# A change to a kernel

A Trainium2 kernel in raw Bass. Each change is traced through the code before it is run; then its result is given, and at the end why.

## The inputs

From the reference program:

~~~python
D_MODEL = 1024
BATCH = 1
SEQ = 512
DEPTH = 1
HEAD_DIM = 64
ATTN_HEADS = 8
ATTN_W = ATTN_HEADS * HEAD_DIM
CONV_W = 256
MEM_HEADS = 4
MEM_W = MEM_HEADS * HEAD_DIM
MIX_W = ATTN_W + CONV_W + MEM_W
N_MEM = 256
DILATED_PATTERNS = ((128, 1), (512, 4), (2048, 16))
ROPE_THETA = 500000.0
ROT_DIM = HEAD_DIM // 4
CONV_K = 31
FFN_CONV_K = 3
D_FF = 2816
IN_COLS = 3 * ATTN_W + 2 * CONV_W + MEM_W
SPLITS = (ATTN_W, 2 * ATTN_W, 3 * ATTN_W, 3 * ATTN_W + 2 * CONV_W)
NORM_EPS = 1e-6
NEG_INF = -1e30
DEPTH_2 = 2
FOX_HEADS = 8
NSA_HEADS = 8
NSA_KV_HEADS = 2
NSA_GROUP = NSA_HEADS // NSA_KV_HEADS
CMP_BLOCK = 32
CMP_STRIDE = 16
CMP_HIDDEN = 4 * HEAD_DIM
SEL_BLOCK = 64
SEL_TOPK = 16
WINDOW = 512
Q_BLOCK = 128
ROPE_DIM = HEAD_DIM // 4
D_FF_2 = 4 * D_MODEL
RMS_EPS = 1e-6
FORGET_BIAS_INIT = 3.0
FORCE_SCORE = 1e6
NEG_BIG = -1e30
FOX_W = FOX_HEADS * HEAD_DIM
NSA_W = NSA_HEADS * HEAD_DIM
KV_W = NSA_KV_HEADS * HEAD_DIM
D_IN = sum(SPLITS_2)
def setup_inputs(seed=0):
    out = dict(first_inputs(seed))
    for name, value in second_inputs(seed + 1).items():
        if name != "x":
            out[name + "_2"] = value
    return out
def setup_inputs(seed=0):
    import zlib
    import numpy as np
    out = dict(_drawn_inputs(seed))
    spreads = {}
    factors = {'mix_norm_g': 6.98,
     'mem_norm_g': 8.0,
     'q_norm_g': 8.0,
     'k_norm_g': 8.0,
     'mq_norm_g': 8.0,
     'mk_norm_g': 8.0,
     'conv_dw_b': 4.167,
     'conv_ln_g': 6.126,
     'conv_ln_b': 7.287,
     'ffn_norm_g': 3.717,
     'ffn_dw_b': 3.722,
     'norm_mix_2': 7.44,
     'b_forget_2': 5.378,
     'cmp_pos_2': 8.0,
     'cmp_b1_2': 8.0,
     'cmp_b2_2': 8.0,
     'norm_mlp_2': 3.831,
     'norm_final_2': 2.867}
    for name, (base, spread) in spreads.items():
        noise = np.random.default_rng([zlib.crc32(name.encode()), seed]).standard_normal(out[name].shape)
        drawn = base * np.exp(spread * noise) if base else spread * noise
        out[name] = __import__('jax').numpy.asarray(drawn.astype(out[name].dtype))
    for name, factor in factors.items():
        out[name] = (out[name] * factor).astype(out[name].dtype)
    return out
~~~

## The kernel

This version passes the check below. Parts that the changes do not touch are left out, as marked.

~~~python
import numpy as np
import concourse.bass as bass
from concourse import mybir
from contextlib import ExitStack
P = 128
S = 512
D = 1024
DC = D // P
HD = 64
NMEM = 256
CONV_K, CONV_W = 31, 256
HALO = CONV_K // 2
FF1, FF2 = 2816, 4096
LAYERS = 2
CMP_LEN, CMP_STEP = 32, 16
NCMP = (S - CMP_LEN) // CMP_STEP + 1
EPS = 1e-6
BIG = 1e30
TT = S // P
RING = 3
SINES_AT = 7
B_IN1, B_OUT1, B_UP1, B_DOWN1 = 0, 22, 30, 74
DOWN1_BLOCKS = 3
B_L = B_DOWN1 + DC * DOWN1_BLOCKS
# ... lines 25 to 28 left out
IN2, TURNS, GATES, BOTH, OUT2, UPDOWN = 0, 7, 31, 47, 55, 63
LAYER_BLOCKS = UPDOWN + 64
# ... lines 31 to 38 left out
PAR, _at = {}, 0
for _n, _w in _PAR:
    PAR[_n] = (_at, _w)
    _at += _w
NPAR = _at
WAKE = 18
EARLY = PAR["ffn_g"][0]
def build(nc, xT, memT, positions, wstream, params, fconst, bconst, lncount, trig2, out):
# ... lines 47 to 50 left out
    with ctx:
        KIB = 1024
        base = 16512
        def at(name, shape, dtype, offset):
            return nc.alloc_sbuf_tensor_at(name, [P, *shape], dtype, offset=base + offset)
        def sem(name):
# ... lines 57 to 62 stand in the diff
        hn_lo = at("hn_lo", [DC, S], f32r, 68 * KIB)
        R = 84 * KIB
        T = R + 88 * KIB
        q1 = at("q1", [4, S], f32, R)
        k1 = at("k1", [4, S], f32, R + 8 * KIB)
        v1 = at("v1", [TT, 512], f32, R + 24 * KIB)
# ... lines 69 to 108 left out
        fgs = at("fgs", [S], f32, R + 53 * KIB + 128)
# ... lines 110 to 120 left out
        cs2 = at("cs2", [2, S], f32, R + 82 * KIB)
# ... lines 122 to 138 left out
        prow = at("prow", [4, S], f32, T)
        pT = at("pT", [4, S], f32, T + 8 * KIB)
        pT2 = at("pT2", [4, S], f32, R + 16 * KIB)
        yrow = at("yrow", [4, S], f32, T)
        yout = at("yout", [DC, S], f32, 52 * KIB)
# ... lines 144 to 151 stand in the diff
        zero = at("zero", [1], f32, Q + 32 + 1024 + 512)
        cols = at("cols", [4, 64], f32, Q + 32)
        cmpc = at("cmpc", [4, TT, 8], f32, Q + 32 + 1024)
        rs = at("rs", [S], f32, Q + 64 + 1024 + 512)
        csc = at("csc", [2, 32], f32, Q + 64 + 1024 + 512 + 2048)
        assert base + Q + 64 + 1024 + 512 + 2048 + 256 <= nc.sbuf_usable_end
# ... lines 158 to 163 stand in the diff
        headsel = bc[:, 5 * P + 4 * 248:].rearrange("p (h n) -> p h n", h=8)
        def pcol(name, i=0, n=1):
            a = PAR[name][0] + i
            return par[:, a:a + n]
        ps = [ctx.enter_context(nc.psum_tensor(f"bank{i}", [P, S], f32)) for i in range(8)]
        w_loaded = [sem(f"w_loaded{i}") for i in range(RING)]
        wake_set, zero_set, w_rounded, w_split, blocks_done = sem("wake_set"), sem("zero_set"), sem("w_rounded"), sem("w_split"), sem("blocks_done")
        x_loaded = [sem(f"x_loaded{n}") for n in range(4)]
        mem_loaded, par_loaded, mask_loaded, pos_loaded, lnc_loaded = (
            sem(n) for n in ("mem_loaded", "par_loaded", "mask_loaded", "pos_loaded", "lnc_loaded"))
        norm_sq, norm_sum, norm_rt, norm_hi, norm_lo = (
            sem(n) for n in ("norm_sq", "norm_sum", "norm_rt", "norm_hi", "norm_lo"))
        par_early, fc_loaded, norm_cols = sem("par_early"), sem("fc_loaded"), sem("norm_cols")
        norm_acc, norm_ri, norm_row = sem("norm_acc"), sem("norm_ri"), sem("norm_row")
        csc_kept, trig_scaled = sem("csc_kept"), sem("trig_scaled")
        rope_split, rot_rounded = sem("rope_split"), sem("rot_rounded")
        rs_kept, rs_applied, rope_in, gated = sem("rs_kept"), sem("rs_applied"), sem("rope_in"), sem("gated")
        act_took, dve_took, dve_chain, act_chain = (
            sem(n) for n in ("act_took", "dve_took", "dve_chain", "act_chain"))
# ... lines 183 to 189 left out
        scored, row_min, row_exp, row_sum, p_scaled, p_turned, p_kept, pv_done = (
            sem(n) for n in ("scored", "row_min", "row_exp", "row_sum", "p_scaled", "p_turned", "p_kept",
# ... lines 192 to 194 left out
        ln_ri, ln_row = sem("ln_ri"), sem("ln_row")
# ... lines 196 to 199 left out
        fg_turned, fg_abs, fg_exp, fg_log, fg_cum, fg_parts = (
            sem(n) for n in ("fg_turned", "fg_abs", "fg_exp", "fg_log", "fg_cum", "fg_parts"))
# ... lines 202 to 208 left out
        trig2_loaded, out_full, out_stored = sem("trig2_loaded"), sem("out_full"), sem("out_stored")
        tiles, taken = [], {"act": 0, "dve": 0, "w1": 0}
# ... lines 211 to 214 left out
        def tile(kind, i, block, n, bank=None):
# ... lines 216 to 234 left out
        LIN = []
# ... lines 236 to 256 left out
        def took(t):
            return {"act": act_took, "dve": dve_took, "w1": w1_took}[tiles[t][5]], tiles[t][6]
# ... lines 259 to 268 left out
        NORM_AFTER = {2: OUT1, 3: DN1, 4: LIN[0]["out"], 5: LIN[0]["down1"], 6: LIN[1]["out"], 7: LIN[1]["down1"]}
# ... lines 270 to 272 left out
        NORM_G = {0: "mix_g", 1: "mem_g", 2: "ffn_g", 3: "norm_mix0", 4: "norm_mlp0", 5: "norm_mix1",
# ... lines 274 to 277 left out
        UN = [(k, p + 4 * r, t) for p in range(4) for both in ((0, 3), (1, 2)) for k in ("sel", "win")
              for t in both for r in range(2)]
        units, FIRST = list(U1), {"b1": 0}
# ... lines 281 to 286 left out
        def width(u):
            kind, _, t = units[u][:3]
            return S if kind == "b1" else NMEM if kind == "mem" else P * (t + 1)
# ... lines 290 to 309 left out
        def group_output(u):
            _, h, t = units[u][:3]
            t2 = units[u + 2][2]
            both, row = ((ya_hi, ya_lo), h // 2) if units[u][0] == "fox" else ((yn_hi, yn_lo), h % 4)
            return [y[:, row, :].rearrange("p (t n) -> p t n", n=P)[:, t:t2 + 1:t2 - t, :] for y in both]
        def turned(u):
            return pT2 if units[u][0] == "fox" and (u - FIRST["fox", units[u][3]]) // 4 % 2 else pT
        def values_read(j):
            if units[j][0] == "sel":
                return pv_sel, sum(1 for v in range(0, j + 1, 4) if units[v][0] == "sel")
            return pv_done, outputs_before(j) + 1
        def outputs_before(u):
            pairs = sum(1 for v in range(0, u, 2) if units[v][0] in ("b1", "mem"))
# ... lines 323 to 328 stand in the diff
            sp.dma_start(w_raw[:, 0, :], wstream[0]).then_inc(w_loaded[0], 16)
            for n in range(4):
                sp.dma_start(x[:, 2 * n:2 * n + 2, :], xT[:, 2 * n:2 * n + 2, :]).then_inc(x_loaded[n], 16)
            for s in range(1, RING):
                sp.dma_start(w_raw[:, s, :], wstream[s]).then_inc(w_loaded[s], 16)
            sp.dma_start(mem_x[:, :, :], memT).then_inc(mem_loaded, 16)
            def load(slot, b, unsplit_before=False):
                if unsplit_before:
                    sp.wait_ge(blocks_done, b + (1 - RING))
                else:
                    sp.wait_ge(w_split, b + (1 - RING))
                sp.dma_start(w_raw[:, slot, :], wstream[b]).then_inc(w_loaded[slot], 16)
# ... lines 341 to 348 left out
            for n, (b0, b1) in enumerate(RUNS):
                b0 = max(b0, SINES_AT)
# ... lines 351 to 368 left out
        def _(pool):
            def split(slot, loads, b, first=False):
                pool.wait_ge(w_loaded[slot], loads * 16)
                if not first:
                    pool.wait_ge(blocks_done, b + (1 - RING))
                nc.gpsimd.tensor_tensor(w_hi[:, slot, :], w_raw[:, slot, :], zeros,
                                        ALU.add).then_inc(w_rounded, 1)
                pool.wait_ge(w_rounded, b + 1)
                nc.gpsimd.tensor_tensor(w_lo[:, slot, :], w_raw[:, slot, :], w_hi[:, slot, :].bitcast(f32),
                                        ALU.subtract).then_inc(w_split, 1)
# ... lines 379 to 381 left out
            zeros = bass.AP(zero[:, :].tensor, zero[:, :].offset, [zero[:, :].ap[0], [0, 1024]])
            pool.wait_ge(zero_set, 1)
            for s in range(RING):
                split(s, 1, s, first=True)
            def split_run(b0, b1):
                with pool.Fori(0, (b1 - b0) // RING) as turn:
                    for j in range(RING):
# ... lines 389 to 396 stand in the diff
                            slot, loads = (b1 + j) % RING, turn * 2 + ((b1 + j) // RING + 1)
                            if j in (0, 3):
                                pool.wait_ge(w_loaded[slot], loads * 16)
                                pool.wait_ge(w_split, turn * 6 + (b1 + j))
                                pool.sem_inc(w_rounded, 1)
                                pool.sem_inc(w_split, 1)
                            else:
                                split(slot, loads, turn * 6 + (b1 + j))
        @block.tensor
        def _(pe):
            last_on_bank = {}
            def linear(t, hi, lo, cols_, chunks, ready=None, first_chunk=0, last=True, base=0, part=None):
                kind, i, block_, n, bank, _, _ = tiles[t]
                c0, c1 = part or (0, chunks)
                if c0 == 0:
                    if bank in last_on_bank:
                        pe.wait_ge(*took(last_on_bank[bank]))
                    last_on_bank[bank] = t
                for c in range(c0, c1):
                    b_, j = block_ + (c + base) // 8, (c + base) % 8
                    if j == 0 or c == 0:
                        pe.wait_ge(w_split, b_ + 1)
                    if ready is not None:
                        pe.wait_ge(ready[0], ready[1] + c + 1)
                    wh, wl = w_hi[:, b_ % RING, j * P:(j + 1) * P], w_lo[:, b_ % RING, j * P:(j + 1) * P]
                    a_h, a_l = hi[:, first_chunk + c, 0:cols_], lo[:, first_chunk + c, 0:cols_]
                    nc.tensor.matmul(ps[bank][:, 0:cols_], wh, a_h, start=c == 0, stop=False)
                    nc.tensor.matmul(ps[bank][:, 0:cols_], wh, a_l, start=False, stop=False)
                    mm = nc.tensor.matmul(ps[bank][:, 0:cols_], wl, a_h, start=False, stop=c == chunks - 1)
                    if last and (j == 7 or c == chunks - 1):
                        mm.then_inc(blocks_done, 1)
            def linear_end(t, hi, lo, half, c0, c1):
                _, _, block_, _, bank, _, _ = tiles[t]
                if half == c0 == 0:
                    pe.wait_ge(*took(last_on_bank[bank]))
                cs_, sums = end_half(half), ps[(bank, 0)[half]]
                for c in range(c0, c1):
                    b_, j = block_ + c // 8, c % 8
                    if half == 0 and j == 0:
                        pe.wait_ge(w_split, b_ + 1)
# ... lines 437 to 454 left out
            def end_spread(half):
                pe.wait_ge(end_ri, half + 1)
                for t in (2 * half, 2 * half + 1):
                    col = ri[:, t:t + 1]
                    mm = nc.tensor.matmul(ps[5 + half][:, t * P:(t + 1) * P],
# ... lines 460 to 465 stand in the diff
                pe.wait_ge(w_split, b_ + 1)
                for c in range(4 * q, 4 * q + 4):
                    rows, j = slice(64 * (c % 2), 64 * (c % 2) + 64), c % 4
                    mm = nc.tensor.matmul(ps[bank][rows, kv * 256:(kv + 1) * 256], cmp_g[:, kv, c, :],
                                          w_raw[:, b_ % RING, j * 256:(j + 1) * 256], start=c < 2, stop=c >= 14)
                mm.then_inc(blocks_done, 1)
# ... lines 472 to 478 left out
            def norm_rows(n):
                pe.wait_ge(norm_acc, adds_before(n + 1))
                if n == 2:
                    pe.wait_ge(qk_final, len(QK))
                else:
                    pe.wait_ge(norm_rt, n)
                nc.tensor.matmul(ps[7][:, :], mean1024, acc[:, :], start=True, stop=True).then_inc(norm_sum, 1)
            def norm_mean_half(n, part, cols_=S):
# ... lines 487 to 495 left out
                src = (sq if n != 1 else sqm)[:, last, :] if part else (acc if n != 1 else accm)[:, :]
# ... lines 497 to 513 left out
            def linear_pair(ta, tb, ready, n=None):
                for c in range(DC):
                    linear(ta, hn_hi, hn_lo, S, DC, ready, part=(c, c + 1))
                    linear(tb, hn_hi, hn_lo, S, DC, part=(c, c + 1))
                    if n is not None and c == 3:
                        norm_rows(n)
            def turn_tile(src, bank, n, rows=P):
                for t in range(n):
                    mm = nc.tensor.transpose(ps[bank][:, t * rows:(t + 1) * rows], src[0:rows, t * P:(t + 1) * P],
                                             ident[0:rows, 0:rows])
                return mm
# ... lines 525 to 534 left out
            def scores(i, u0, freed, n=2):
                kind = units[i][0]
                for u in range(i, i + n):
                    _, h, t = units[u][:3]
                    w = width(u)
                    if u - u0 < 4:
                        pe.wait_ge(*freed[u - u0])
                    elif in_place(u - 4):
                        pe.wait_ge(p_scaled, u - 3)
                    else:
                        pe.wait_ge(row_min if units[u - 4][0] == "b1" else row_exp, u - 3)
                    if kind == "fox":
                        nc.tensor.matmul(s_bank(u)[:, 0:w], headsel[0:96, h, :], c3[0:96, 0:w], start=True, stop=False)
                for u in range(i, i + n):
                    _, h, t = units[u][:3]
                    w = width(u)
                    r = slice(HD * (u % 2), HD * (u % 2) + HD)
                    if kind == "b1":
                        q_, k_ = q1[r, h // 2, t * P:(t + 1) * P], k1[r, h // 2, :]
                    elif kind == "mem":
                        q_, k_ = qm[r, h // 2, t * P:(t + 1) * P], km[r, h // 2, :]
                    elif kind == "fox":
                        q_, k_ = qa[r, h // 2, t * P:(t + 1) * P], ka[r, h // 2, 0:w]
                    else:
                        q_ = qb[r, h % 4, t * P:(t + 1) * P]
                        k_ = ksw[r, 0 if kind == "sel" else 1, 0:w]
                    mm = nc.tensor.matmul(s_bank(u)[:, 0:w], q_, k_, start=kind != "fox", stop=True)
                    mm.then_inc(scored, 1)
            def turn(j, u0):
                for u in (j, j + 1):
                    pe.wait_ge(p_scaled, u + 1)
                    if u - 2 >= u0:
                        pe.wait_ge(p_kept, u - 1)
# ... lines 568 to 570 left out
                    mm.then_inc(p_turned, 1)
            def values(j):
                kind, _, t = units[j][:3]
                n = width(j) // P
                pe.wait_ge(p_kept, j + 2)
# ... lines 576 to 578 left out
                for c in range(n):
                    for u in (j, j + 1):
                        h = units[u][1]
                        rows = slice(HD * (u - j), HD * (u - j) + HD)
# ... lines 583 to 589 left out
            def group_values(j):
                kind, h, t = units[j][:3]
                t2 = units[j + 2][2]
                pe.wait_ge(p_kept, j + 4)
# ... lines 594 to 596 left out
                for c in range(t2 + 1):
                    for r in range(2):
                        first = h * HD if kind == "fox" else 0
                        v_ = keys[:, c, first + r * HD:first + (r + 1) * HD]
                        rows = slice(HD * r, HD * r + HD)
# ... lines 602 to 609 left out
                        mm = nc.tensor.matmul(ps[6][HD * r:HD * r + HD, 0:2 * P], vbd[:, r, (h % 4) * HD:(h % 4 + 1) * HD],
                                              cprobT[:, t:t2 + 1:t2 - t, r * P:(r + 1) * P], start=False, stop=True)
                mm.then_inc(pv_sel if kind == "sel" else pv_done, 1)
            def attend_first(u1, freed):
                for j in range(0, u1 + 4, 4):
# ... lines 615 to 623 stand in the diff
                        values(j - 2)
                    if j < u1:
                        turn(j, 0)
                    for n in range(j, j + 4):
                        between1(n)
            def attend(u0, un, freed, gate_tiles, mix):
# ... lines 630 to 653 left out
                pe.wait_ge(c_kept, TT * (LIN_OF[u0] + 1))
# ... lines 655 to 687 left out
            def between1(i):
                if i == 4:
                    pe.wait_ge(ln_ri, 1)
                    for t in range(TT):
                        col = lni[:, t:t + 1]
                        mm = nc.tensor.matmul(ps[3][:, t * P:(t + 1) * P],
                                              bass.AP(col.tensor, col.offset, [col.ap[0], [0, P]]), ident,
                                              start=True, stop=True)
                    mm.then_inc(ln_row, 1)
            def compressed_scores(u0, t):
# ... lines 698 to 703 left out
                for pair in range(4):
                    both = ps[3][:, 0:8 * NCMP].rearrange("p (g s n) -> p g s n", g=2, s=4)[:, :, pair, :]
# ... lines 706 to 717 left out
            for i in range(len(IN1) + 2):
# ... lines 719 to 746 left out
                if 0 <= i - 1 < len(IN1):
# ... lines 748 to 760 left out
                    if t in TURNED:
# ... lines 762 to 766 left out
                        turn_tile(vt1[:, TURNED[t] % 2, :], 6, w // P).then_inc(v_turned, 1)
                if 0 <= i - 2 < len(IN1) and IN1[i - 2] in QK:
# ... lines 769 to 775 left out
                    turn_tile(tmp[:, 2, :], 7, tokens(t) // P).then_inc(qk_row, 1)
# ... lines 777 to 791 left out
            for l in range(LAYERS):
# ... lines 793 to 797 left out
                def finish(m):
# ... lines 799 to 806 left out
                    if kind == "v":
                        pe.wait_ge(*took(t))
                        pe.wait_ge(v_kept, v_done)
                        turn_tile(sq[:, v_done % 2, :], 6, TT).then_inc(v_turned, 1)
                        v_done += 1
                for i in range(len(jobs) + 2):
                    if i == 0:
                        pe.wait_ge(mask_loaded, 16)
                    if i < len(jobs) and tiles[jobs[i]][0] == "w1":
                        if tiles[jobs[i]][1] == 0:
                            pe.wait_ge(norm_rt, 4 + 2 * l)
                        if tiles[jobs[i]][1] % 2 == 0:
# ... lines 819 to 825 stand in the diff
                        pe.wait_ge(*took(jobs[i - 3]))
                        pe.wait_ge(fg_parts, l + 1)
                        scores(FIRST["fox", l], FIRST["fox", l], first_free)
                        linear(jobs[i], hn_hi, hn_lo, S, DC, part=(4, DC))
                    elif i < len(jobs) - 1 and i > 2 and tiles[jobs[i - 1]][0] == "w1":
                        linear(jobs[i], hn_hi, hn_lo, S, DC, part=(0, 4))
                        finish(i - 2)
                        linear(jobs[i], hn_hi, hn_lo, S, DC, part=(4, DC))
                    elif i in (15, 25):
# ... lines 835 to 838 left out
                        linear(jobs[i], hn_hi, hn_lo, S, DC, part=(4, DC))
                    elif 1 < i < len(jobs):
                        linear(jobs[i], hn_hi, hn_lo, S, DC)
                        if tiles[jobs[i - 2]][0] == "w1":
                            linear_w1(jobs[i - 2], 1)
                    if 0 <= i - 1 < len(jobs) and not (i < len(jobs) and tiles[jobs[i]][0] == "w1"):
# ... lines 845 to 851 stand in the diff
                            mm = nc.tensor.matmul(ps[4][0:8, t * P:S], lf[:, t, :], tri[:, 0:S - t * P],
                                                  start=t == 0, stop=t == TT - 1)
                        mm.then_inc(fg_cum, 1)
                    if i == 15:
                        pe.wait_ge(*took(ph["cmp"][1]))
                        for g in range(2):
                            for f in range(2):
                                mm = nc.tensor.matmul(ps[4][:, g * NCMP:(g + 1) * NCMP], pcol(f"w2_k{l}", f * P, P),
# ... lines 860 to 866 left out
                    if i == 25:
                        pe.wait_ge(*took(ph["cmp"][3]))
# ... lines 869 to 876 left out
                u0, u1 = FIRST["fox", l], FIRST["nsa", l] + len(UN)
                attend(u0, FIRST["nsa", l], first_free, ph["gates"], [pair[0] for pair in ph["mix"]])
                for m in range(DC):
# ... lines 880 to 882 left out
                    if m == 0:
                        pe.wait_ge(o_lo, outputs_before(u1))
# ... lines 885 to 915 left out
        def _(act):
# ... lines 917 to 940 left out
            def norm(n, src):
                for c in range(DC):
# ... lines 943 to 947 left out
                    A(sq[:, c % 2, :], src[:, c, :], ACT.Square).then_inc(norm_sq, 1)
                act.wait_ge(norm_sum, n + 1)
                A(rt[:, 0:TT], ps[7][:, 0:TT], ACT.Sqrt, bias=pcol("eps")).then_inc(norm_rt, 1)
            def norm_end():
                for c in range(DC - 1):
                    act.wait_ge(dve_took, tiles[NORM_AFTER[7][c]][6])
# ... lines 954 to 960 left out
                for half in range(2):
# ... lines 962 to 965 left out
                    A(rt[:, ts_], end_bank(half)[:, ts_], ACT.Sqrt, bias=pcol("eps")).then_inc(end_rt, 1)
            def norm_ahead(n, ts_):
                for c in range(DC):
                    act.wait_ge(dve_took, tiles[ts_[c]][6])
                    A(hn_hi[:, c, :], x[:, c, :], ACT.Identity, scale=pcol(NORM_G[n], c)).then_inc(norm_hi, 1)
# ... lines 971 to 976 left out
                A(rt[:, :], ps[7][:, :], ACT.Sqrt, bias=pcol("eps")).then_inc(norm_rt, 1)
            def exp_row(u):
                kind, w = units[u][0], width(u)
                act.wait_ge(row_min, u + 1)
                src = srow[:, u % 4, :] if kind == "b1" else s_bank(u)[:, 0:w]
# ... lines 982 to 985 left out
                else:
                    ins.then_inc(row_sum, 1)
                    act.wait_ge(row_sum, sum(1 for v in units[:u + 1] if v[0] in GATED))
                    _, h, t = units[u][:3]
                    a_ = 3 * h + (1 if kind == "sel" else 2)
                    A(cols[:, 3, k:k + 1], cols[:, 1, k:k + 1], ACT.Copy, scale=gates[:, t, a_:a_ + 1]).then_inc(row_exp, 1)
            def keep_turned(u):
                act.wait_ge(p_turned, u + 1)
                A(turned(u)[:, u % 4, 0:width(u)], ps[4 + u % 2][:, 0:width(u)], ACT.Copy).then_inc(p_kept, 1)
            def attend_first(u1):
                for j in range(0, u1 + 4, 4):
                    if 0 < j < u1:
# ... lines 998 to 1008 stand in the diff
            def attend(u0, un, gate_tiles):
                for g in range(9):
                    j = u0 + 4 * g
                    if g:
                        keep_turned(j - 4)
                        keep_turned(j - 3)
# ... lines 1015 to 1027 left out
                for g in range(1, 17):
# ... lines 1029 to 1033 left out
                    act.wait_ge(*took(gate_tiles[g - 1]))
# ... lines 1035 to 1049 left out
            def compressed_keep(u0, t):
                act.wait_ge(c_turned, TT * LIN_OF[u0] + t + 1)
# ... lines 1052 to 1054 left out
            act.dma_start(par[:, EARLY:], params[:, EARLY:]).then_inc(par_loaded, 16)
# ... lines 1056 to 1063 left out
            for i in range(len(IN1) + 1):
# ... lines 1065 to 1080 left out
                if i < len(IN1):
                    t = IN1[i]
                    kind, idx, _, _, bank = tiles[t][:5]
# ... lines 1084 to 1142 left out
            for c in range(2):
                act.wait_ge(ln_full, c + 1)
                A(lny[:, c, :], lny[:, c, :], ACT.Silu, bias=pcol("ln_b", c)).then_inc(act_chain, 1)
# ... lines 1146 to 1148 left out
            for j in range(22 + 1):
                for k in range(2):
                    if j < 22:
# ... lines 1152 to 1156 left out
                        A(yrow[:, (2 * j + k) % 4, :], ps[tiles[t][4]][:, :], ACT.Identity, scale=pcol("ffn_w", 3 * ch + 1),
                          bias=pcol("ffn_b", ch)).then_inc(ff_lin, 1)
                    p_ = j - 1
                    if p_ >= 0 and k == 0:
                        act.wait_ge(*took(UP1[2 * p_]))
# ... lines 1162 to 1166 left out
            for l in range(LAYERS):
                ph = LIN[l]
                norm_ahead(3 + 2 * l, LIN[0]["down1"] if l else DN1)
                act.dma_start(cs2[:, :, :], trig2).then_inc(trig2_loaded, 16)
                jobs = ph["in"]
                for i in range(len(jobs) + 1):
                    if i < len(jobs):
                        t = jobs[i]
                        kind, idx, _, _, bank = tiles[t][:5]
                        if kind in ("qr", "kr"):
                            act.wait_ge(blocks_done, filled(t))
                        elif kind not in ("cp", "w1"):
                            act.wait_ge(rs_applied, SCALED[t])
                        src = ps[bank]
                        if kind == "kz":
                            A(ka[:, idx, :], src[:, :], ACT.Copy).then_inc(act_took, 1)
                        elif kind == "v":
                            vi = v_done + V_SEQ[idx]
# ... lines 1185 to 1191 stand in the diff
                            A(rope_hi[:, rn % 2, :], src[:, :], ACT.Copy,
                              scale=-0.125 if kind == "qr" else 1.0).then_inc(rope_in, 1)
                        elif kind == "cmp":
                            if idx:
                                act.wait_ge(cmp_full, 2 * l + 1)
                            for g in range(2):
                                A(cmp_t[0:64, g, :], src[64 * g:64 * g + 64, :], ACT.Copy)
                                ins = A(cmp_t[64:128, g, 0:S - 1], src[64 * g:64 * g + 64, 1:S], ACT.Copy)
                            ins.then_inc(act_took, 1)
# ... lines 1201 to 1208 left out
                    if i >= 2 and tiles[jobs[i - 2]][0] == "w1" and tiles[jobs[i - 2]][1] % 2:
                        t = jobs[i - 2]
                        kv = tiles[t][1] // 2
                        act.wait_ge(blocks_done, filled(t))
                        A(w1sum[:, :], ps[7][:, kv * 256:(kv + 1) * 256], ACT.Copy).then_inc(w1_kept, 1)
                        act.wait_ge(w1_folded, 2 * l + kv + 1)
                        for f in range(2):
                            a_ = P + (2 * kv + f) * 2 * NCMP
                            A(hidc[:, kv, f, :], ps[4][:, a_:a_ + 2 * NCMP], ACT.Gelu_apprx_tanh,
                              bias=pcol(f"b1_{'kv'[kv]}{l}", f)).then_inc(w1_took, 1)
# ... lines 1219 to 1228 left out
                for half in range(2):
                    for i, t in enumerate(ph[f"up{half}"]):
                        n = 22 + 32 * l + 16 * half + i
                        act.wait_ge(*took(t))
                        act.wait_ge(ff_lo, n - 1)
                        if half and i == 0:
                            act.wait_ge(blocks_done, filled(ph["down0"][-1]))
# ... lines 1236 to 1244 left out
        def _(dve):
# ... lines 1246 to 1265 left out
            def scale(t):
                dve.wait_ge(blocks_done, filled(t))
                bank = ps[tiles[t][4]]
                V.tensor_tensor(bank[:, :], bank[:, :], rs[:, :], ALU.mult).then_inc(rs_applied, 1)
# ... lines 1270 to 1284 left out
            def norm_low(n, src, hi, lo, chunks):
                for c in chunks:
                    dve.wait_ge(norm_hi, DC * n + c + 1)
                    V.scalar_tensor_tensor(out=lo[:, c, :], in0=src[:, c, :], scalar=pcol(NORM_G[n], c),
                                           in1=hi[:, c, :].bitcast(f32), op0=ALU.mult, op1=ALU.subtract).then_inc(norm_lo, 1)
# ... lines 1290 to 1295 left out
            def conv_tap():
# ... lines 1297 to 1301 left out
                src, w = conv_in[:, c, k:k + S], pcol("conv_w", c * CONV_K + k)
                run = ps[3][:, :]
                if k == 0:
                    dve.wait_ge(*took(IN1[2 * c]))
                    dve.wait_ge(par_loaded, 16)
                    if c:
                        dve.wait_ge(conv_taps, n)
                    ins = V.tensor_scalar(run, src, w, pcol("conv_b", c), ALU.mult, ALU.add)
                else:
                    dve.wait_ge(conv_taps, n)
                    ins = V.scalar_tensor_tensor(out=conv_acc[:, c, :] if k == CONV_K - 1 else run, in0=src,
# ... lines 1313 to 1321 stand in the diff
                dve.wait_ge(c_scored, TT * LIN_OF[u0] + t + 1)
                sc = ps[3][:, 0:8 * NCMP].rearrange("p (h n) -> p h n", h=8)
                mn = cmpc[:, 0, t, :]
                link(V.tensor_reduce(mn, sc, AX.X, ALU.min))
                mnb = bass.AP(mn.tensor, mn.offset, [mn.ap[0], [1, 8], [0, NCMP]])
                V.tensor_tensor(crow[:, 0:8 * NCMP].rearrange("p (h n) -> p h n", h=8), sc, mnb,
                                ALU.subtract).then_inc(c_shift, 1)
            def compressed_scale(u0, t):
                dve.wait_ge(c_exp, TT * LIN_OF[u0] + t + 1)
# ... lines 1331 to 1337 left out
                w_ = cmpc[:, 3, t, :]
# ... lines 1339 to 1368 left out
            def write_output(j, hi, lo, n):
                dve.wait_ge(pv_done, outputs_before(j) + 1)
                src = ps[6][:, P * right_pair(j):P * right_pair(j) + P] if units[j][0] in ("b1", "mem") else ps[6][:, 0:n]
                if len(hi.shape) == 3:
                    src = src.rearrange("p (h n) -> p h n", n=P)
                V.tensor_copy(hi, src).then_inc(o_hi, 1)
                dve.wait_ge(o_hi, outputs_before(j) + 1)
                V.tensor_tensor(lo, src, hi.bitcast(f32), ALU.subtract).then_inc(o_lo, 1)
            def attend_first(u1):
                for j in range(0, u1 + 4, 4):
                    if j < u1:
# ... lines 1380 to 1395 stand in the diff
                    if g:
                        minima(j)
                    minima(j + 2)
                    if g:
                        scale_rows(j)
# ... lines 1401 to 1407 left out
                for g in range(1, 17):
# ... lines 1409 to 1413 left out
                    dve.wait_ge(blocks_done, filled(gate_tiles[g - 1]))
# ... lines 1415 to 1424 left out
            def add_residual(ts_, n=None):
                for m, t in enumerate(ts_[:-1] if n == 7 else ts_):
                    dve.wait_ge(blocks_done, filled(t))
# ... lines 1428 to 1430 left out
                    if n is not None and n < 7:
                        dve.wait_ge(norm_hi, DC * n + m + 1)
                        V.scalar_tensor_tensor(out=hn_lo[:, m, :], in0=x[:, m, :], scalar=pcol(NORM_G[n], m),
                                               in1=hn_hi[:, m, :].bitcast(f32), op0=ALU.mult,
                                               op1=ALU.subtract).then_inc(norm_lo, 1)
# ... lines 1436 to 1439 left out
            for c in range(DC):
# ... lines 1441 to 1443 left out
                if c >= 2:
                    dve.wait_ge(norm_lo, c - 1)
# ... lines 1446 to 1480 left out
            for i in range(len(IN1) + 2):
# ... lines 1482 to 1507 left out
                if 0 <= i - 1 < len(IN1) and IN1[i - 1] in QK:
                    t = IN1[i - 1]
                    kind, idx, _, _, bank = tiles[t][:5]
                    if t in ROPE:
                        n = ROPE[t]
                        part = (t1, ri)[n % 2]
# ... lines 1514 to 1538 left out
                if 0 <= i - 2 < len(IN1) and IN1[i - 2] in QK:
# ... lines 1540 to 1543 left out
                    if t in ROPE:
                        n = ROPE[t]
                        part = (t1, ri)[n % 2]
                        dve.wait_ge(rope_sum, n + 1)
                        if kind == "q":
                            V.tensor_tensor(q1[:, idx, :], ps[7][:, :], part[:, :], ALU.mult).then_inc(qk_final, 1)
                        else:
                            V.tensor_tensor(k1[:, idx, :], ps[7][:, :], part[:, :], ALU.mult).then_inc(qk_final, 1)
# ... lines 1552 to 1567 left out
            for j in range(22 + 1):
                for k in range(2):
# ... lines 1570 to 1572 left out
                    if p_ >= 0 and k == 0:
                        dve.wait_ge(*took(UP1[2 * p_ + 1]))
# ... lines 1575 to 1582 left out
                    if j < 22:
                        t = UP1[2 * j + k]
                        ch, y, src = j + 22 * k, yrow[:, (2 * j + k) % 4, :], ps[tiles[t][4]]
# ... lines 1586 to 1592 left out
            for l in range(LAYERS):
                ph = LIN[l]
                dve.wait_ge(blocks_done, B_L + l * LAYER_BLOCKS)
                V.memset(kc[:, :, :], 0.0)
                V.memset(vbd[:, :, :], 0.0)
                V.memset(cmp_g[:, :, :, 2 * NCMP:], 0.0)
                V.tensor_copy(rot_r[:, :], rot).then_inc(rot_rounded, 1)
# ... lines 1600 to 1608 stand in the diff
                        t = jobs[i - 2]
                        kind, idx, _, _, bank = tiles[t][:5]
                        dve.wait_ge(fg_parts, l + 1)
                        dve.wait_ge(trig_scaled, 2 * (l + 1))
                        dve.wait_ge(roped, roped_n - len(ROPE))
                        dve.wait_ge(rotated, roped_n + 1)
                        V.scalar_tensor_tensor(out=t1[:, :], in0=ps[bank][:, :], scalar=-0.125 if kind == "qr" else 1.0,
                                               in1=cs2[:, 0, :], op0=ALU.mult, op1=ALU.mult).then_inc(dve_took, 1)
                        link(V.tensor_tensor(ps[5][:, :], ps[5][:, :], cs2[:, 1, :], ALU.mult))
                        dve.wait_ge(*took(t))
# ... lines 1619 to 1623 left out
                    if i < len(jobs) and tiles[jobs[i]][0] in ("qr", "kr"):
                        kind, idx, _, _, bank = tiles[jobs[i]][:5]
# ... lines 1626 to 1633 left out
                    if i == 26:
                        dve.wait_ge(cmp_out, 2 * l + 2)
                        a_ = PAR[f"b2_v{l}"][0]
                        for r in range(4):
                            ins = V.tensor_tensor(vbd[32 * r:32 * r + NCMP, :, r * HD:(r + 1) * HD],
                                                  ps[6][0:NCMP, 0:P].rearrange("p (g d) -> p g d", g=2),
                                                  par[0:NCMP, a_:a_ + P].rearrange("p (g d) -> p g d", g=2), ALU.add)
                        ins.then_inc(cmp_kept, 1)
                        minima(FIRST["fox", l])
                        scale_rows(FIRST["fox", l])
                    if i < len(jobs) and tiles[jobs[i]][0] == "cp":
# ... lines 1645 to 1650 stand in the diff
                            V.tensor_tensor(cs2[:, n, :], cs2[:, n, :], rs[:, :], ALU.mult).then_inc(trig_scaled, 1)
                    if i < len(jobs) and tiles[jobs[i]][0] == "cmp":
                        kv = tiles[jobs[i]][1]
                        dve.wait_ge(*took(jobs[i]))
                        for g in range(2):
                            src = cmp_t[:, g, 0:1]
                            src = bass.AP(src.tensor, src.offset, [src.ap[0], [2, 16], [CMP_STEP, NCMP]])
                            d = cmp_g[:, kv, :, g * NCMP:(g + 1) * NCMP]
# ... lines 1659 to 1662 left out
                    if i == 3:
                        dve.wait_ge(fg_turned, l + 1)
                        z, za, ze = z32[:, 0, :, :], z32[:, 1, :, :], z32[:, 2, :, :]
                        w_, s_, s2, p_, mz = (s8[:, n, :, :] for n in range(5))
# ... lines 1667 to 1694 left out
                    if i == 17:
                        dve.wait_ge(roped, roped_n - len(ROPE))
                        dve.wait_ge(cmp_out, 2 * l + 1)
                        V.tensor_scalar(t1[:, 0:62], ps[4][:, 0:62], pcol(f"b2_k{l}"), None, ALU.add).then_inc(cmp_biased, 1)
                    if i == 19:
                        dve.wait_ge(cmp_rot, l + 1)
                        for g in range(2):
# ... lines 1702 to 1705 left out
                            rows = slice(64 * g, 64 * g + 64)
# ... lines 1707 to 1758 left out
    at = {"ga": (glu, 0, 256), "gg": (glu, 128, 256), "q": (w, 0, P), "k": (w, 512, P), "v": (w, 1024, P),
          "qm": (w, 2048, P), "km": (kvm, 0, P), "vm": (kvm, 256, P)}
# ... lines 1761 to 1783 left out
        out.append(np.stack([_blocks(ga), _blocks(gb)], axis=1).reshape(-1, P, 1024))
# ... lines 1785 to 1789 left out
    return np.ascontiguousarray(np.concatenate(out, axis=0))
def _params(i):
    f = np.float32
    par = np.zeros((P, NPAR), f)
    def put(name, a):
        at, w = PAR[name]
# ... lines 1796 to 1832 left out
def _constants():
# ... lines 1834 to 1839 left out
            rot[h + d, h + d + 8] = 1.0
    headmean = (p[:, None] // HD == p[None, :] // HD).astype(f) / HD
    tri = (np.arange(S)[None, :] >= p[:, None]).astype(f)
    end = np.arange(NCMP) * CMP_STEP + CMP_LEN - 1
    valid0 = np.zeros((P, 32), f)
# ... lines 1845 to 1852 stand in the diff
    cmask = np.broadcast_to(cmask, (P, TT, 8, NCMP)).reshape(P, -1)
    sel = np.zeros((P, 8, P), f)
    for h in range(8):
        for part in (0, 32, 64):
            sel[part + h, h, :] = 1.0
    bconst = np.concatenate([np.eye(P, dtype=f), causal, cmask, sel.reshape(P, -1)], axis=1).astype(np.dtype("bfloat16"))
    i = np.arange(S)
# ... lines 1860 to 1887 left out
~~~

## The check

Each version is built for the chip and then run in the instruction-level simulator with its race detector on. The run must end, and the outputs must be finite and agree with the reference within bounds. A version can fail by a data race, a semaphore race, a deadlock, NaN or inf, wrong values, a read of memory that it has not written, or a refusal by the build. The simulator fills memory that was never written with NaN and refuses most reads of bytes that still belong to an earlier tile. The race detector takes semaphore waits and drains, with what follows from them, as order. Queue order serves between TensorE's matmuls and transposes, except in the row-tile case below; on another engine it does not order a compute instruction's write after an earlier compute instruction's read, whatever the distance. It also counts as data races, when nothing orders them, two engines on one PSUM bank and 32-partition quadrant, reads included; two matmuls from different row tiles of one tiling mode into one bank and quadrant; and two Pool instructions in which different Q7 cores both read or both write the same 16 partitions, the cores being counted from each operand's start partition. A wait on an engine's compute instruction covers its earlier compute instructions. Most reads of SBUF or PSUM bytes last written under another tensor's name are refused, padding included.

## Change 1, to the kernel above

~~~diff
--- before.py
+++ after.py
@@ -57,6 +57,7 @@
             return ctx.enter_context(nc.semaphore(name))
         w_raw = at("w_raw", [RING, 1024], f32, 0)
         w_hi = at("w_hi", [RING, 1024], f32r, 12 * KIB)
+        w_gate = at("w_gate", [RING, 1024], f32, 12 * KIB)
         w_lo = at("w_lo", [RING, 1024], f32r, 24 * KIB)
         x = at("x", [DC, S], f32, 36 * KIB)
         hn_hi = at("hn_hi", [DC, S], f32r, 52 * KIB)
@@ -144,8 +145,8 @@
         Q = T + 16 * KIB
         par = at("par", [NPAR], f32, Q)
         Q += (NPAR * 4 + 31) // 32 * 32
-        fc = at("fc", [5 * P + S + 96], f32, Q)
-        Q += (5 * P + S + 96) * 4
+        fc = at("fc", [5 * P + S + 128], f32, Q)
+        Q += (5 * P + S + 128) * 4
         bc = at("bc", [5 * P + 4 * 248 + 8 * P], bf16, Q)
         Q += (5 * P + 4 * 248 + 8 * P) * 2
         neg_g = at("neg_g", [2], f32, Q)
@@ -158,6 +159,7 @@
         ident, rot, headmean, mean1024, mean256 = (fc[:, i * P:(i + 1) * P] for i in range(5))
         tri = fc[:, 5 * P:5 * P + S]
         valid0 = fc[:, 5 * P + S:5 * P + S + NCMP]
+        fold_gate = fc[:, 5 * P + S + 96:5 * P + S + 128]
         fold = fc[:, 5 * P + S + 32:5 * P + S + 32 + 2 * NCMP]
         identb, causal = bc[:, 0:P], bc[:, P:5 * P]
         cmask = bc[:, 5 * P:5 * P + 4 * 248].rearrange("p (t n) -> p t n", t=4)
@@ -323,6 +325,9 @@
             return pairs + sum(1 for v in range(0, u, 4) if units[v][0] in ("fox", "win"))
         RUNS = [(RING, B_L + TURNS), (B_L + TURNS + 24, B_L + LAYER_BLOCKS + TURNS),
                 (B_L + LAYER_BLOCKS + TURNS + 24, NBLOCKS)]
+        GATE_BLOCK = [B_L + l * LAYER_BLOCKS + IN2 for l in range(LAYERS)]
+        def gate_weights(slot):
+            return w_gate[:, slot, 0:DC * 32]
         block = ctx.enter_context(nc.Block())
         @block.sync
         def _(sp):
@@ -389,8 +394,24 @@
                         split((b0 + j) % RING, turn + ((b0 + j) // RING + 1), turn * RING + (b0 + j))
                 for b in range(b0 + (b1 - b0) // RING * RING, b1):
                     split(b % RING, b // RING + 1, b)
+            def scale_gate(l):
+                b = GATE_BLOCK[l]
+                slot = b % RING
+                pool.wait_ge(w_loaded[slot], 16 * (b // RING + 1))
+                pool.wait_ge(blocks_done, b + (1 - RING))
+                pool.wait_ge(par_loaded, 16)
+                pool.sem_inc(w_rounded, 1)
+                w_ = w_raw[:, slot, :].rearrange("p (c n) -> p c n", n=P)[:, :, 0:32]
+                g_ = pcol(NORM_G[3 + 2 * l], 0, DC)
+                nc.gpsimd.tensor_tensor(gate_weights(slot).rearrange("p (c n) -> p c n", n=32), w_, bass.AP(g_.tensor, g_.offset, [g_.ap[0], [1, DC], [0, 32]]),
+                                        ALU.mult).then_inc(w_split, 1)
             for n, (b0, b1) in enumerate(RUNS):
-                split_run(b0, b1)
+                if n < LAYERS:
+                    split_run(b0, GATE_BLOCK[n])
+                    scale_gate(n)
+                    split_run(GATE_BLOCK[n] + 1, b1)
+                else:
+                    split_run(b0, b1)
                 if b1 < NBLOCKS:
                     with pool.Fori(0, 4) as turn:
                         for j in range(6):
@@ -460,6 +481,22 @@
                                           bass.AP(col.tensor, col.offset, [col.ap[0], [0, P]]),
                                           ident, start=True, stop=True)
                 mm.then_inc(end_row, 1)
+            def linear_gate(t, n):
+                _, _, block_, _, bank, _, _ = tiles[t]
+                pe.wait_ge(*took(last_on_bank[bank]))
+                last_on_bank[bank] = t
+                pe.wait_ge(w_split, block_ + 1)
+                for c in range(DC):
+                    pe.wait_ge(*took(NORM_AFTER[n][c]))
+                    rows = slice(32 * (c % 4), 32 * (c % 4) + 32)
+                    mm = nc.tensor.matmul(ps[bank][rows, :], gate_weights(block_ % RING)[:, 32 * c:32 * c + 32], x[:, c, :],
+                                          start=c < 4, stop=c >= 4)
+                mm.then_inc(blocks_done, 1)
+            def turn_gate():
+                for t in range(TT):
+                    mm = nc.tensor.matmul(ps[4][:, t * 32:(t + 1) * 32], fgs[:, t * P:(t + 1) * P], fold_gate,
+                                          start=True, stop=True)
+                mm.then_inc(fg_turned, 1)
             def linear_w1(t, half):
                 _, n, block_, _, bank, _, _ = tiles[t]
                 kv, b_, q = n // 2, block_ + 3 * half, 2 * (n % 2) + half
@@ -615,9 +652,11 @@
                     if j < u1:
                         if units[j] == ("mem", 0, 0):
                             pe.wait_ge(qk_final, len(QK))
-                        if j:
+                        if j > 4:
                             scores(j, 0, freed)
                         scores(j + 2, 0, freed)
+                        if j == 0:
+                            scores(4, 0, freed)
                     if j:
                         turn(j - 2, 0)
                         values(j - 4)
@@ -819,7 +858,11 @@
                             pe.wait_ge(cmp_full, 2 * l + tiles[jobs[i]][1] // 2 + 1)
                         linear_w1(jobs[i], 0)
                     elif i == 0:
-                        linear_pair(jobs[0], jobs[1], (norm_lo, DC * (3 + 2 * l)), 3 + 2 * l)
+                        for c in range(DC):
+                            linear(jobs[1], hn_hi, hn_lo, S, DC, (norm_lo, DC * (3 + 2 * l)), part=(c, c + 1))
+                            if c == 5:
+                                linear_gate(jobs[0], 3 + 2 * l)
+                                norm_rows(3 + 2 * l)
                     elif i == len(jobs) - 1:
                         linear(jobs[i], hn_hi, hn_lo, S, DC, part=(0, 4))
                         pe.wait_ge(*took(ph["in"][1]))
@@ -845,7 +888,7 @@
                         finish(i - 1)
                     if i == 2:
                         pe.wait_ge(*took(jobs[0]))
-                        turn_tile(fgs[:, :], 4, TT, 32).then_inc(fg_turned, 1)
+                        turn_gate()
                     if i == 7:
                         pe.wait_ge(fg_log, l + 1)
                         for t in range(TT):
@@ -998,11 +1041,14 @@
                         exp_row(j)
                     if j:
                         keep_turned(j - 2)
-                        keep_turned(j - 1)
+                        if units[j - 1][0] == "b1":
+                            keep_turned(j - 1)
                     if 0 < j < u1:
                         exp_row(j + 1)
                     if j < u1:
                         exp_row(j + 2)
+                        if j:
+                            act.wait_ge(p_turned, j)
                         exp_row(j + 3)
                         keep_turned(j)
                         keep_turned(j + 1)
@@ -1185,7 +1231,7 @@
                             act.wait_ge(v_turned, vi - 1)
                             A(sq[:, vi % 2, :], src[:, :], ACT.Copy).then_inc(act_took, 1)
                         elif kind == "gate":
-                            A(fgs[0:32, :], src[0:32, :], ACT.Identity, bias=par[0:32, PAR[f"fgate_b{l}"][0]:PAR[f"fgate_b{l}"][0] + 1]).then_inc(act_took, 1)
+                            A(fgs[:, :], src[:, :], ACT.Identity, bias=pcol(f"fgate_b{l}")).then_inc(act_took, 1)
                         elif kind in ("qr", "kr"):
                             rn = roped_n + idx + (4 if kind == "kr" else 0)
                             act.wait_ge(roped, max(rn - 1 - len(ROPE), 0))
@@ -1313,9 +1359,10 @@
                                                  scalar=w, in1=run, op0=ALU.mult, op1=ALU.add)
                 ins.then_inc(conv_taps, 1)
             def between1(i):
-                if i == 6:
-                    dve.wait_ge(ln_row, 1)
-                    for c in range(2):
+                if i in (4, 8):
+                    if i == 4:
+                        dve.wait_ge(ln_row, 1)
+                    for c in (i // 4 - 1,):
                         V.scalar_tensor_tensor(out=lny[:, c, :], in0=conv_acc[:, c, :], scalar=pcol("ln_g", c),
                                                in1=ps[3][:, :], op0=ALU.mult, op1=ALU.mult).then_inc(ln_full, 1)
             def compressed_shift(u0, t):
@@ -1380,16 +1427,20 @@
                         if j:
                             minima(j)
                         minima(j + 2)
+                    if j and units[j - 1][0] == "mem":
+                        dve.wait_ge(p_turned, j)
+                        V.tensor_copy(turned(j - 1)[:, (j - 1) % 4, 0:width(j - 1)],
+                                      ps[5][:, 0:width(j - 1)]).then_inc(p_kept, 1)
+                    if j < u1:
                         for u in (j, j + 1):
                             scale_row(u)
-                    for n in range(j, j + 4):
-                        between1(n)
                     if j:
                         dve.wait_ge(pv_done, outputs_before(j))
                         write_output(j - 4, *output(j - 4), P)
                         write_output(j - 2, *output(j - 2), P)
                     if j < u1:
                         scale_rows(j + 2)
+                    between1(j)
             def attend(u0, un, gate_tiles):
                 for g in range(9):
                     j = u0 + 4 * g
@@ -1600,9 +1651,6 @@
                 link(V.memset(c3[:, :], 0.0))
                 norm_factor(3 + 2 * l)
                 jobs = ph["in"]
-                dve.wait_ge(trig2_loaded, 16 * (l + 1))
-                V.tensor_copy(csc[:, :, 0:NCMP],
-                              cs2[:, :, CMP_LEN - 1:CMP_LEN - 1 + CMP_STEP * (NCMP - 1) + 1:CMP_STEP]).then_inc(csc_kept, 1)
                 dve.wait_ge(rs_kept, 3 + 2 * l)
                 for i in range(len(jobs) + 2):
                     if 0 <= i - 2 < len(jobs) and tiles[jobs[i - 2]][0] in ("qr", "kr"):
@@ -1645,6 +1693,10 @@
                         dve.wait_ge(blocks_done, filled(jobs[i]))
                         V.scalar_tensor_tensor(out=qa[:, tiles[jobs[i]][1], :], in0=ps[tiles[jobs[i]][4]][:, :], scalar=-0.125,
                                                in1=rs[:, :], op0=ALU.mult, op1=ALU.mult).then_inc(dve_took, 1)
+                    if i == 5:
+                        dve.wait_ge(trig2_loaded, 16 * (l + 1))
+                        V.tensor_copy(csc[:, :, 0:NCMP],
+                                      cs2[:, :, CMP_LEN - 1:CMP_LEN - 1 + CMP_STEP * (NCMP - 1) + 1:CMP_STEP]).then_inc(csc_kept, 1)
                     if i == 6:
                         dve.wait_ge(csc_kept, l + 1)
                         for n in range(2):
@@ -1845,8 +1897,9 @@
     valid0[:, :NCMP] = end[None, :] <= p[:, None]
     n = np.arange(64)
     both = ((p[:, None] % 64 == n[None, :]) & (n[None, :] < 2 * NCMP)).astype(f)
+    parts = (p[:, None] % 32 == np.arange(32)[None, :]).astype(f)
     fconst = np.concatenate([np.eye(P, dtype=f), rot, headmean, np.full((P, P), 1 / D, f),
-                             np.full((P, P), 1 / CONV_W, f), tri, valid0, both], axis=1)
+                             np.full((P, P), 1 / CONV_W, f), tri, valid0, both, parts], axis=1)
     causal = np.concatenate([np.zeros((P, 3 * P), f), np.where(p[None, :] > p[:, None], f(BIG), f(0))], axis=1)
     q = np.arange(S).reshape(TT, P).T
     cmask = np.where(end[None, None, None, :] <= q[:, :, None, None], f(0), f(BIG))
~~~

### Trace

1. The diff, in order.
- `w_gate`: f32 alias of `w_hi` at 12 KiB.
- `fc` gains 32 columns (128 bytes); `fold_gate` names columns 96:128 after `tri`.
- `GATE_BLOCK` and `gate_weights` are added.
- Pool: `scale_gate` replaces the split of one block per layer, and `split_run` is cut in two there.
- PE: `linear_gate` and `turn_gate` are added; `scores(4)` moves to j=0; the layer's first pair is rewritten.
- ACT: `keep_turned(j - 1)` stays only for b1, and a `p_turned` wait is added. The gate copy covers 128 rows.
- DVE: `between1` is split over 4 and 8; a DVE `p_kept` copy is added; the `csc` copy moves to i==5.
- `_constants`: `parts` is added.

2. Pool loops. B_L = 74+24 = 98 and LAYER_BLOCKS = 127, so the gate blocks are 98 and 225. `split_run(3, 98)` makes 31 trips (3..95), then 96 and 97. `split_run(99, 105)` makes 2 trips. Run 2: `split_run(129, 225)` makes 32 trips; `split_run(226, 232)` starts at slot 1, loads 76, and makes 2. Every block is covered once. Block 98 uses slot 2 and waits for 16*33, the same formula as `split`.

3. Can the bare `pool.sem_inc(w_rounded, 1)` overtake an engine increment? Block 97's split waited `w_rounded` >= 98 before its subtract, so the count is exactly 98; it becomes 99, and block 99 then waits for 100. `w_split` rises on the multiply itself, so no sequencer increment passes the subtract of 97. This closes.

4. Alias bytes. The multiply writes `w_gate` slot 2 after `blocks_done` >= 96, which covers block 95, the slot's last `w_hi` reader. PE reads it as `w_gate` after `w_split` >= 99. The next `w_hi` write there is block 101, behind `blocks_done` >= 99, which counts the gate's last matmul. The `w_raw` refill waits `w_split`. Names and order both hold. `pcol` is read after `par_loaded`. All Pool operands start at partition 0, so each Q7 core stays on its own 16 partitions.

5. `linear_gate`. For c=0..3 the output rows are 0, 32, 64, 96 with `start=True`; c=4..7 accumulate there. Does one start clear another quadrant's sum? The Trainium skill's PSUM page limits the clear to the bank and the quadrants written, and M=32 is one quadrant, so no. K is 128 throughout, so no row tiles differ. `x[:, c, :]` is read after `took(NORM_AFTER[n][c])`, the residual's `dve_took`. Later residual writes wait `blocks_done` of later tiles.

6. Block order. PE runs jobs[1] for c=0..5, then the gate (`blocks_done` 99), then c=6, 7 (100). jobs[1] needs `w_split` >= 100; pool needs only `blocks_done` >= 97 for block 99, already reached. No cycle. `ready` is now on jobs[1], so each `norm_lo` chunk is still awaited. `norm_rows` moves from c==3 to c==5; the `norm_lo` chunks come from `add_residual`, which needs no `norm_sum`.

7. Gate value. x times (g·w) equals the old normalised product once `scale` multiplies the whole bank by `rs`. Four quadrants then hold partial sums. ACT adds `pcol(fgate_b)` to all 128 rows: is the bias counted four times? `_params` starts from `np.zeros((P, NPAR))`, and the old read used rows 0:32. The `put` line for it is left out; nothing shown fills rows 32 and up. `fold_gate[p, n]` is p%32==n, so `fgs[:, tile].T @ fold_gate` yields tokens by 32 at `t * 32`, as the transpose did. All 128 `fgs` rows are now written first. What shares rows 32..127 of its bytes is in left-out lines.

8. Constants. Columns: 640+512+32+64+32 = 1280, matching 5*P+S+128, and `parts` begins at 96 past `tri`. Space: base 16512 plus 188 KiB gives 209024; fc 5120, bc 5312, tail 3904 give 223360 plus par. NPAR is left out, so the total cannot be formed; growth is 128 bytes.

9. `scores(4, 0)` at j=0 waits `row_min` >= 1 and 2. The DVE loop calls `minima(j)` only for j nonzero, so units 0 and 1 have their minima outside it. j=4 then issues only `scores(6)`, and j=8 issues 8 and 10. `scored` still rises in unit order.

10. `p_kept` now has two incrementing engines for mem. Can a wait be met by the wrong one? For iteration j: ACT keeps j-2, DVE keeps j-1 after `p_turned` >= j. PE's `turn(j - 2)` waits up to j-2, and those increments precede `p_turned` j. `values(j - 4)` waits j-2, already met. `values(j - 2)` waits j, needing both increments in either order. Unit j cannot be kept before `turn(j)`, which follows `values(j - 2)`. The `turn(j)` wait on j-1, which DVE alone could have met, comes after the wait on j. No ambiguous wait remains.

11. Memory of that copy. (j-1)%2 = 1 gives bank 5; ACT's j-2 uses bank 4. PE rewrites bank 5 in `turn(j)` after `p_kept` >= j. Slot (j-1)%4 of `pT` was read by `values(j - 6)`, ahead of `p_turned` j in PE order. `exp_row(j + 3)` reuses `prow` slot (j-1)%4, formerly protected by the dropped keep; `act.wait_ge(p_turned, j)` restores that.

12. Deadlock of the new DVE wait: `p_turned` j needs `p_scaled` j, from the previous `scale_rows(j + 2)`, and `scores(j + 2)`, whose waits concern units j-2 and j-1, finished one iteration earlier. At j=u1 the last unit is kept by exactly one engine. No cycle.

13. `between1`: at j=4 DVE waits `ln_row`, which PE raises at the end of its j=4. PE's needs there include `p_kept` 4 and `p_scaled` 6; DVE scaled 4 and 5 earlier in that iteration. c=1 reads `ps[3]` at j=8; b1 scores cannot be using that bank, since the row matmul already wrote it among them. `ln_full` still reaches 2 before ACT's Silu.

14. `csc`: the `trig2_loaded` wait travels with the copy at i==5; i==6 scales `cs2` only after `csc_kept`, and the printed rotary reads of `cs2` wait `trig_scaled`.

15. Forecast: no fault follows from the printed lines. The riskiest access is the shared `p_kept` around bank 5 and `pT`, closed by `values(j - 2)` waiting for j before `turn(j)`. Left-out aliases of `fgs`, the bias placement and the space total carry the residual doubt.

Verdict before the run: it passes the check (chance of passing: 80 in 100).

### Result

The version passed the check. It also gave the right result on a Trainium2 chip.

## Why change 1 passed

A near version failed with a data race:

~~~text
RaceCondition: Single-core race (core 0)
WRITE(prow_127) without proper synchronization with prior op READ(prow_127) which is PE instruction #995, but this WRITE is only synchronized with PE instructions through #994.
Prior Instruction I-2081 :  PE Matmult wait:S[p_kept]>=34 out=[dt.float32@bank5_set:[[512, 128], [1, 128]]] in=[dt.float32@fc_133_set:[[1280, 128], [1, 128]], dt.float32@prow_127_set+1536:[[2048, 128], [1, 128]]] start_tensor_calc=True stop_tensor_calc=True is_transpose=True tile_size=(128, 128) tile_position=(0, 0) 
[cut]
~~~

From that version to this one:

~~~diff
--- before.py
+++ after.py
@@ -1048,4 +1048,6 @@
                     if j < u1:
                         exp_row(j + 2)
+                        if j:
+                            act.wait_ge(p_turned, j)
                         exp_row(j + 3)
                         keep_turned(j)
~~~

The easiest place to break is the reuse of a `prow` slot on ACT once DVE takes over copying the mem units j-1. The removed `keep_turned(j - 1)` did two jobs. It copied the turned row, and its wait for `p_turned` >= j proved that PE had finished reading slot (j-1)%4 before `exp_row(j + 3)` wrote that slot. For b1 the call stays. For mem only the copy moved to DVE, and that wait orders DVE alone.

The near version lacks only `if j:` and `act.wait_ge(p_turned, j)`. Its message names a PE transpose that waits for `p_kept` >= 34, writes bank5 and reads `prow` at element 1536. In `turn`, unit 35 waits for 34, and 35%4 = 3 gives 3*512 = 1536. The unordered write is therefore likely `exp_row(39)` at j=36, since the writer is not named. ACT had kept unit 34 but nothing there waited for the turn of 35, which fits synchronization only through #994. The added wait asks for `p_turned` >= 36, which covers unit 35.

The deciding rule comes from the check's text and the message: a write after another engine's read needs a semaphore path, and a different engine's wait alone does not supply it. The copy itself is ordered: `values(j - 2)` waits for `p_kept` >= j before `turn(j)` reuses bank 5.

The trace in hindsight. The forecast was right. Step 11 decided it: it saw that `exp_row(j + 3)` reuses slot (j-1)%4, that the dropped keep had protected it, and that `act.wait_ge(p_turned, j)` restores the order. The near run confirms this for unit 35. Step 13 rested on the left-out `s_bank` when it ruled b1 scores out of `ps[3]`. Step 9 took the minima of units 0 and 1 from left-out lines. Steps 7 and 8 left open the bias rows, the aliases of `fgs` and the space total. The build, the simulator pass and the right result on the chip settle these for this version.

To carry over. When a copy and its semaphore wait move from one engine to another, check which later writes on the old engine relied on that wait, here the reuse of a source slot four units on, and find the wait that now orders them.
